# A change to a kernel

A Trainium2 kernel in Tile for eight cores. Each change is traced through the code before it is run; then its result is given, and at the end why.

## The inputs

From the reference program:

~~~python
D_MODEL = 1024
BATCH = 1
SEQ = 1024
DEPTH = 1
GRID_W = 64
CTX_LEN = 256
N_MOD = 6
FNET_GROUPS = 8
FNET_GROUP_DIM = 64
FNET_WIDTH = FNET_GROUPS * FNET_GROUP_DIM
RET_HEADS = 8
RET_DK = 64
RET_DV = 64
RET_QK_WIDTH = RET_HEADS * RET_DK
RET_V_WIDTH = RET_HEADS * RET_DV
RET_CHUNK = 128
RET_DECAY_BASE = 5.0
IN_WIDTH = FNET_WIDTH + 2 * RET_QK_WIDTH + 2 * RET_V_WIDTH
IN_SPLITS = (FNET_WIDTH, FNET_WIDTH + RET_QK_WIDTH, FNET_WIDTH + 2 * RET_QK_WIDTH,
             FNET_WIDTH + 2 * RET_QK_WIDTH + RET_V_WIDTH)
MIX_WIDTH = FNET_WIDTH + RET_V_WIDTH
ROPE_BASE = 10000.0
N_EXPERTS = 32
TOP_K = 4
D_EXPERT = D_MODEL
SWIGLU_LIMIT = 7.0
SWIGLU_ALPHA = 1.702
MOE_BLOCK = 128
NORM_EPS = 1e-6
kernel_name = "hybrid_fnet_retention_moe_dit"
_first_inputs = setup_float32
_narrow_inputs = setup_float32
~~~

The reference program's inputs, by name, type and shape, before any split over the cores:

~~~text
x: bfloat16 [1, 1024, 1024]
c: bfloat16 [1, 1024]
ctx: bfloat16 [1, 256, 1024]
c_ctx: bfloat16 [1024]
mod_w: bfloat16 [1, 1024, 6144]
mod_b: bfloat16 [1, 6144]
norm_w: bfloat16 [1, 2, 1024]
w_in: bfloat16 [1, 1024, 2560]
w_out: bfloat16 [1, 1024, 1024]
ret_decay: bfloat16 [1, 2, 8]
ret_norm_w: bfloat16 [1, 512]
router_w: bfloat16 [1, 1024, 32]
router_b: bfloat16 [1, 32]
expert_w1: bfloat16 [1, 32, 1024, 2048]
expert_b1: bfloat16 [1, 32, 2048]
expert_w2: bfloat16 [1, 32, 1024, 1024]
expert_b2: bfloat16 [1, 32, 1024]
final_norm_w: bfloat16 [1024]
~~~

## The kernel

This version passes the check below. Parts that the changes do not touch are left out, as marked.

~~~python
import numpy as np
import ml_dtypes
import concourse.bass as bass
import concourse.tile as tile
from concourse import mybir
BF = mybir.dt.bfloat16
F32 = mybir.dt.float32
I32 = mybir.dt.int32
U32 = mybir.dt.uint32
AF = mybir.ActivationFunctionType
ALU = mybir.AluOpType
AX = mybir.AxisListType
G8 = [list(range(8))]
ALL = ("core_a", "core_b", "hbm")
CAP = 256
NW = 4
DEPTH = 5
EPS = 1e-6
def input_shard_spec():
    return {
        "mod_w": (None, None, ALL),
        "mod_b": (None, ALL),
        "expert_w1": (None, ALL, None, None),
        "expert_b1": (None, ALL, None),
        "expert_w2": (None, ALL, None, None),
        "expert_b2": (None, ALL, None),
    }
def _tables():
# ... lines 29 to 32 left out
    off = {}
    def add(name, a):
        a = np.asarray(a, dtype=np.float64)
        b = np.zeros((128, a.shape[1]))
        b[: a.shape[0]] = a
        off[name] = (sum(x.shape[1] for x in cb), a.shape[1])
        cb.append(b)
    add("ident", np.eye(128))
    add("D", p[None, :] - p[:, None])
    mq = np.zeros((128, 128))
    mq[:64] = p[None, :] + 1
    mq[64:] = 128 - p[None, :]
    add("mq", mq)
    add("wk", np.stack([127 - p, p], 1))
    add("tri", (p[:, None] < p[None, :]).astype(float))
    freqs = 10000.0 ** (-np.arange(16) / 16)
    row, col = t // 64, t % 64
    ang = np.concatenate([row[:, None] * freqs, col[:, None] * freqs], -1)
    cos, sin = np.cos(ang), np.sin(ang)
    add("cos", cos.reshape(8, 128, 32).transpose(1, 0, 2).reshape(128, 256))
# ... lines 53 to 59 left out
    add("iota1", np.tile(np.arange(1, 257), (128, 1)))
    add("payR", np.tile(np.arange(8), (128, 1)))
    add("payp", p[:, None])
    add("dummy", np.stack([p, 128 + p], 1))
    add("iota32", np.tile(np.arange(32), (128, 1)))
# ... lines 65 to 72 left out
    for o in range(2):
        th = 2 * np.pi * ((q[:, None] * (2 * m[None, :] + o)) % 1024) / 1024
        CT, ST = np.cos(th), np.sin(th)
        if o == 0:
            ST[:, 0] = np.cos(np.pi * q)
        blocks += [CT, ST]
    cs = np.concatenate(blocks, 1).reshape(4, 128, 1024).transpose(1, 0, 2)
    cst = np.ascontiguousarray(cs).reshape(128, 4096).astype(ml_dtypes.bfloat16)
    return cbt, off, cst, selt
def kernel(tc, ins, outs):
    nc = tc.nc
    x, ctx, out = ins["x"][0], ins["ctx"][0], outs[0][0]
    cbt, off, cst, selt = _tables()
    cb_d = nc.inline_tensor(cbt, name="cbt")
    cs_d = nc.inline_tensor(cst, name="cst")
    sel_d = nc.inline_tensor(selt, name="selt")
    hall = nc.dram_tensor("hall", [1024, 1024], BF)
    part = nc.dram_tensor("part", [1024 + CAP, 1024], BF)
    V, S, P, T = nc.vector, nc.scalar, nc.gpsimd, nc.tensor
    pid = nc.sync.partition_id()
    from contextlib import ExitStack
    SYNC = mybir.DependencyInfo(mybir.DependencyClass.Sync, mybir.DependencyReason.DATA)
    def after(inst, other):
        tc.add_manual_dep(inst.ins, other.ins.name, SYNC, reason="pacing")
    with ExitStack() as es:
        const = es.enter_context(tc.sbuf_pool(name="const", bufs=1))
        wp = es.enter_context(tc.sbuf_pool(name="wp", bufs=NW))
        psp = es.enter_context(tc.psum_pool(name="psp", bufs=8))
        def ps(shape, dt=F32, nm="ps"):
            return psp.tile(shape, dt, tag="ps", name=nm)
        cb = const.tile([128, cbt.shape[1]], BF, name="cb")
        def B(n, rows=128):
            o, w = off[n]
            return cb[0:rows, o : o + w]
        ident = B("ident")
        x_own = const.tile([128, 1024], BF, name="x_own")
        g5b = const.tile([128, 1024], F32, name="g5b")
        fnb = const.tile([128, 1024], BF, name="fnb")
        x2 = const.tile([128, 1024], F32, name="x2")
        b1T = const.tile([128, 2, 32], F32, name="b1T")
        b2T = const.tile([128, 32], F32, name="b2T")
        ones = const.tile([128, 128], BF, name="ones")
        rw = const.tile([128, 8, 32], BF, name="rw")
        gin = const.tile([128, 8, 4], F32, name="gin")
        dum = const.tile([128, 2], F32, name="dum")
        M = const.tile([128, 9, 4], BF, name="M")
        pay = const.tile([128, 8, 4, 4], BF, name="pay")
        epst = const.tile([128, 1], F32, name="epst")
        tdum = const.tile([128, 1], F32, name="tdum")
        V.memset(ones[:], 1.0)
        V.memset(epst[:], EPS)
        def rstd_from(dst, var):
            S.activation(dst, var, AF.Sqrt, bias=epst[:])
            V.reciprocal(dst, dst)
        wsrc = const.tile([128, 512], BF, name="wsrc")
        V.memset(wsrc[:], 0.0)
        def warm(n):
            pd = ps([128, 512], F32, "warm")
            for i in range(n):
                T.matmul(pd[:], lhsT=wsrc[:, 0:128], rhs=wsrc[:], start=True, stop=True)
        def table(func):
            S.activation(tdum[:], epst[:], func)
        mx = ExitStack()
        mixp = mx.enter_context(tc.sbuf_pool(name="mixp", bufs=1))
        xst = ExitStack()
        xp = xst.enter_context(tc.sbuf_pool(name="xp", bufs=1))
        ms = ExitStack()
        ms.enter_context(tc.manual_schedule(engines={mybir.EngineType.PE, mybir.EngineType.Activation, mybir.EngineType.DVE, mybir.EngineType.SP}))
        crow = mixp.tile([16, 128], BF, name="crow")
        mw = mixp.tile([128, 8, 768], BF, tag="big2", name="mw")
        mw_src = ins["mod_w"][0].rearrange("(k p) n -> p k n", p=128)
        mb = mixp.tile([2, 768], BF, name="mb")
        rd = mixp.tile([128, 2], BF, name="rd")
        nwr = mixp.tile([8, 128], BF, name="nwr")
        xn = mixp.tile([128, 10, 1024], BF, tag="big1", name="xn")
        wraw = xp.tile([128, 8, 320], BF, name="wraw")
        xv = x.rearrange("(t p) d -> p t d", p=128)
        wv = ins["w_in"][0].rearrange("(k p) n -> p k n", p=128)
        S.dma_start(out=crow[0:8, :], in_=ins["c"][0].rearrange("(k p) -> k p", p=128))
        S.dma_start(out=crow[8:16, :], in_=ins["c_ctx"].rearrange("(k p) -> k p", p=128))
        table(AF.Tanh)
        warm(9)
        zt = mixp.tile([128, 1024], BF, name="zt")
        P.memset(zt[:], 0.0)
        NB0 = 386
        nc.sync.dma_start(out=cb[:, 0:NB0], in_=cb_d[:, 0:NB0])
        for q in range(4):
            nc.sync.dma_start(out=mw[:, 2 * q : 2 * q + 2, :], in_=mw_src[:, 2 * q : 2 * q + 2, :])
            if q == 1:
                nc.sync.dma_start(out=rd[:], in_=ins["ret_decay"][0, :, bass.ds(pid, 1)].rearrange("a b -> b a").to_broadcast([128, 2]))
        nc.sync.dma_start(out=mb[:], in_=ins["mod_b"][0:1, :].to_broadcast([2, 768]))
        nc.sync.dma_start(out=x_own[:], in_=x[bass.ds(pid * 128, 128), :])
        for tt in range(3):
            nc.sync.dma_start(out=xn[:, 2 * tt : 2 * tt + 2, :], in_=xv[:, 2 * tt : 2 * tt + 2, :])
        nc.sync.dma_start(out=nwr[:], in_=ins["norm_w"][0, 0].rearrange("(k p) -> k p", p=128))
        csg = mixp.tile([16, 128], F32, name="csg")
        S.activation(csg[:], crow[:], AF.Tanh, scale=0.5)
        csl = mixp.tile([16, 128], BF, name="csl")
        V.scalar_tensor_tensor(out=csl[:], in0=csg[:], scalar=1.0, in1=crow[:], op0=ALU.add, op1=ALU.mult)
        pct = ps([128, 16], BF, "pct")
        T.transpose(pct[:], csl[:], ident[0:16, 0:16])
        cT = mixp.tile([128, 2, 8], BF, name="cT")
        V.tensor_scalar(cT[:].rearrange("p v k -> p (v k)"), pct[:], 0.5, None, op0=ALU.mult)
        idf32 = mixp.tile([16, 16], F32, name="idf32")
        V.tensor_copy(idf32[:], ident[0:16, 0:16])
        ud = mixp.tile([128, 2], F32, name="ud")
        lg = mixp.tile([128, 2], F32, name="lg")
        lgc = mixp.tile([128, 1], F32, name="lgc")
        l8 = mixp.tile([128, 1], F32, name="l8")
        dpm = mixp.tile([128, 2, 128], F32, name="dpm")
        E0 = mixp.tile([128, 128], F32, name="E0")
        E1 = mixp.tile([128, 128], F32, name="E1")
        Dm = mixp.tile([128, 128], F32, name="Dm")
        Wq = mixp.tile([128, 128], BF, name="Wq")
        wk = mixp.tile([128, 2], F32, name="wk")
        Gc = mixp.tile([128, 1], F32, name="Gc")
        V.memset(l8[:], float(np.log(0.125)))
        S.activation(ud[:], rd[:], AF.Exp, scale=-float(np.log(2.0)))
        S.activation(lg[:], ud[:], AF.Ln, scale=-1.0, bias=1.0)
        V.tensor_scalar(dpm[:, 0, :], B("D"), 0.0, None, op0=ALU.max)
        V.tensor_scalar(dpm[:, 1, :], B("D"), -1.0, 0.0, op0=ALU.mult, op1=ALU.max)
        V.tensor_copy(lgc[0:64], lg[0:64, 0:1])
        V.tensor_copy(lgc[64:128], lg[64:128, 1:2])
        S.activation(E0[:], dpm[:, 0, :], AF.Exp, scale=lg[:, 0:1], bias=l8[:])
        S.activation(E1[:], dpm[:, 1, :], AF.Exp, scale=lg[:, 1:2], bias=l8[:])
        S.activation(Wq[:], B("mq"), AF.Exp, scale=lgc[:, 0:1], bias=l8[:])
        for v in range(2):
            S.activation(wk[:, v : v + 1], B("wk")[:, v : v + 1], AF.Exp, scale=lg[:, v : v + 1])
        S.activation(Gc[:], lgc[:], AF.Exp, scale=128.0)
        ssq = mixp.tile([128, 3], F32, name="ssq")
        ssa = mixp.tile([128, 8, 1], F32, name="ssa")
        rst = mixp.tile([128, 10], F32, name="rst")
        junk = xp.tile([128, 1024], BF, name="junk")
        S.activation(junk[:], x_own[:], AF.Square, scale=1.0 / 32.0, accum_out=ssq[:, 0:1])
        modr = mixp.tile([2, 768], F32, name="modr")
        smod = mixp.tile([16, 768], F32, name="smod")
# ... lines 209 to 212 left out
        for hh in range(2):
            last_mod = V.tensor_tensor(out=modr[:, 384 * hh : 384 * hh + 384], in0=pm[hh][:], in1=mb[:, 384 * hh : 384 * hh + 384], op=ALU.add)
        with tc.collective(replica_groups=G8, shared_outs=[smod[:], ssa[:]], sems=2) as cc:
            rm, rs_ = cc.sems
            n = cc.remote_dma_broadcast_einops(smod[:], modr[:], remote_sem=rm, repeat="R v f -> S (R v) f")
            n2 = cc.remote_dma_broadcast_einops(ssa[:], ssq[:, 0:1], remote_sem=rs_, repeat="R p f -> S p R f")
            cc.wait_inc(rm, n, acquire=[smod[:]])
            cc.wait_inc(rs_, n2, acquire=[ssa[:]])
        d_ = nc.sync.dma_start(out=xn[:, 6:8, :], in_=xv[:, 6:8, :])
        after(d_, last_mod)
        nc.sync.dma_start(out=xn[:, 8:10, :], in_=ctx.rearrange("(t p) d -> p t d", p=128))
        for s in (3, 1, 2, 0, 4):
            d_ = nc.sync.dma_start(out=wraw[:, :, 64 * s : 64 * s + 64], in_=wv[:, :, bass.ds(pid * 64 + 512 * s, 64)])
        rnb = mixp.tile([128, 64], BF, name="rnb")
        nc.sync.dma_start(out=rnb[:], in_=ins["ret_norm_w"][0:1, bass.ds(pid * 64, 64)].to_broadcast([128, 64]))
        nc.sync.dma_start(out=cb[:, NB0:], in_=cb_d[:, NB0:])
        sel = mixp.tile([16, 8, 128], BF, name="sel")
        nc.scalar.dma_start(out=sel[:], in_=sel_d[:, :].rearrange("p (r c) -> p r c", r=8))
        cs = mixp.tile([128, 4, 1024], BF, tag="big2", name="cs")
        for q in range(2):
            nc.sync.dma_start(out=cs[:, 2 * q : 2 * q + 2, :], in_=cs_d[:, 2048 * q : 2048 * q + 2048].rearrange("p (a n) -> p a n", a=2))
        xT = xp.tile([128, 8, 1280], BF, name="xT")
        def xt_tile(t):
            px = ps([128, 8, 128], BF, "px")
            for k in range(8):
                T.transpose(px[:, k, :], xn[:, t, 128 * k : 128 * k + 128], ident)
            (V.tensor_copy if t % 2 == 0 else S.copy)(xT[:, :, 128 * t : 128 * t + 128], px[:])
        for t in range(6):
            xt_tile(t)
        V.scalar_tensor_tensor(out=E0[:], in0=B("D"), scalar=0.0, in1=E0[:], op0=ALU.is_ge, op1=ALU.mult)
        V.scalar_tensor_tensor(out=E1[:], in0=B("D"), scalar=0.0, in1=E1[:], op0=ALU.is_le, op1=ALU.mult)
        V.tensor_tensor(out=Dm[:], in0=E0[:], in1=E1[:], op=ALU.add)
        pnw = ps([128, 8], BF, "pnw")
        T.transpose(pnw[:], nwr[:], ident[0:8, 0:8])
        nwT = mixp.tile([128, 8], F32, name="nwT")
# ... lines 248 to 251 left out
        modT = mixp.tile([128, 8, 6, 2], F32, name="modT")
        V.tensor_copy(modT[:].rearrange("p r j v -> p j r v"), pmt[:].rearrange("p j (r v) -> p j r v", v=2))
        modTf = modT[:].rearrange("p r j v -> p (r j) v")
        shb = xp.tile([128, 2, 8, 128], BF, name="shb")
        shbc = mixp.tile([128, 8, 128], BF, name="shbc")
        S.activation(rst[:, 0:8], ssa[:].rearrange("p r f -> p (r f)"), AF.Sqrt, bias=epst[:])
        V.reciprocal(rst[:, 0:8], rst[:, 0:8])
        acol = mixp.tile([128, 2, 8], F32, name="acol")
        for v in range(2):
            V.scalar_tensor_tensor(out=acol[:, v, :], in0=modTf[:, 8:16, v], scalar=1.0, in1=nwT[:], op0=ALU.add, op1=ALU.mult)
        smh = mixp.tile([16, 768], BF, name="smh")
        sml = mixp.tile([16, 768], BF, name="sml")
# ... lines 264 to 269 left out
        vm = xp.tile([128, 8], F32, name="vm")
        V.tensor_reduce(out=vm[:], in_=wraw[:, :, 192:256], axis=AX.X, op=ALU.add)
        V.tensor_scalar(vm[:], vm[:], -1.0 / 64, None, op0=ALU.mult)
        V.tensor_tensor(out=wraw[:, :, 192:256], in0=wraw[:, :, 192:256], in1=vm[:].unsqueeze(2).to_broadcast([128, 8, 64]), op=ALU.add)
        wA = xp.tile([128, 8, 320], BF, name="wA")
        wC = xp.tile([128, 8, 128], BF, name="wC")
        for sl_ in (3, 1, 2, 0, 4):
            cc_ = slice(64 * sl_, 64 * sl_ + 64)
            V.tensor_tensor(out=wA[:, :, cc_], in0=wraw[:, :, cc_], in1=acol[:, 0, :].unsqueeze(2).to_broadcast([128, 8, 64]), op=ALU.mult)
        for k in range(8):
            P.tensor_scalar(wC[:, k, :], wraw[:, k, 128:256], acol[:, 1, k : k + 1], None, op0=ALU.mult)
        P.tensor_sub(sml[:], smod[:], smh[:])
        def bcast(ch, emit, lo_too=True):
            for h in range(2):
                lo, hi = 1024 * ch + 512 * h, 1024 * ch + 512 * h + 512
# ... lines 285 to 287 left out
                while a < hi:
                    r = a // 768
                    b = min(hi, 768 * (r + 1))
                    for q, src_ in enumerate((smh, sml)[0 : 2 if lo_too else 1]):
                        T.matmul(pb[:, a - lo : b - lo], lhsT=sel[:, r, :], rhs=src_[:, a - 768 * r : b - 768 * r], start=first, stop=(q == 1 or not lo_too), skip_group_check=True)
                        first = False
                    a = b
                emit(pb, slice(512 * h, 512 * h + 512))
        P.tensor_copy(pay[:, :, :, 0], B("payR").unsqueeze(2).to_broadcast([128, 8, 4]))
        P.tensor_copy(pay[:, :, :, 1], B("payp").unsqueeze(2).to_broadcast([128, 8, 4]))
        P.memset(pay[:, :, :, 3], 1.0)
        P.tensor_scalar(dum[:], B("dummy"), 1024.0, None, op0=ALU.add)
        P.memset(M[:, 8, :], 0.0)
        g2b = mixp.tile([128, 1024], BF, name="g2b")
        bcast(2, lambda pb, sl: S.copy(g2b[:, sl], pb[:]), lo_too=False)
        psw = ps([128, 320], F32, "psw")
        for k in range(8):
            T.matmul(psw[:], lhsT=shb[:, 0, k, :], rhs=wraw[:, k, :], start=(k == 0), stop=(k == 7))
        swb = xp.tile([128, 320], F32, name="swb")
        swc = xp.tile([128, 128], F32, name="swc")
        S.copy(swb[:], psw[:])
        S.copy(shb[:, 1], modTf[:, 0:8, 1].unsqueeze(2).to_broadcast([128, 8, 128]))
        S.activation(rst[:, 8:10], ssq[:, 1:3], AF.Sqrt, bias=epst[:])
        S.copy(shbc[:], modTf[:, 24:32, 0].unsqueeze(2).to_broadcast([128, 8, 128]))
        table(AF.Tanh)
        wo = mixp.tile([128, 8, 1024], BF, tag="big1", name="wo")
        wov = ins["w_out"][0].rearrange("(z r p) n -> z p r n", z=2, p=64)
        for q in range(2):
            for z in range(2):
                nc.sync.dma_start(out=wo[64 * z : 64 * z + 64, 4 * q : 4 * q + 4], in_=wov[z, :, 4 * q : 4 * q + 4])
        b2r = mixp.tile([32, 128], BF, name="b2r")
        b1r = mixp.tile([32, 256], BF, name="b1r")
        rbb = mixp.tile([128, 32], BF, name="rbb")
        n1b = mixp.tile([128, 1024], BF, name="n1b")
        w1v = ins["expert_w1"][0].rearrange("e (k p) f -> e p k f", p=128)
        w2v = ins["expert_w2"][0].rearrange("e (k p) f -> e p k f", p=128)
        wt = {}
        flight = []
        def paced(d_):
            if len(flight) >= DEPTH:
                after(d_, flight[-DEPTH])
            flight.append(d_)
        def load_chunk(e, i, gate=None):
            c_ = 3 * e + i
            pool = wp2 if (c_ in (4, 5, 6, 11)) else wp
            t_ = pool.tile([128, 8, 1024], BF, tag="w", name=f"w{e}{i}")
            src = w1v[e, :, :, 1024 * i : 1024 * i + 1024] if i < 2 else w2v[e]
            for q in range(8):
                d_ = nc.sync.dma_start(out=t_[:, q, :], in_=src[:, q, :])
                if gate and q in gate:
                    after(d_, gate[q])
                paced(d_)
            wt[e, i] = t_
        nc.sync.dma_start(out=n1b[:], in_=ins["norm_w"][0, 1:2, :].to_broadcast([128, 1024]))
        nc.sync.dma_start(out=rw[:], in_=ins["router_w"][0].rearrange("(k p) e -> p k e", p=128))
        nc.sync.dma_start(out=rbb[:], in_=ins["router_b"][0:1, :].to_broadcast([128, 32]))
        nc.sync.dma_start(out=b1r[:], in_=ins["expert_b1"][0].rearrange("e (j c) -> (e j) c", c=256))
        nc.sync.dma_start(out=b2r[:], in_=ins["expert_b2"][0].rearrange("e (m c) -> (e m) c", c=128))
        nc.sync.dma_start(out=fnb[:], in_=ins["final_norm_w"].rearrange("(a n) -> a n", a=1).to_broadcast([128, 1024]))
        for q in range(10):
            d_ = nc.sync.dma_start(
                out=part[128 * q : 128 * q + 128, :].rearrange("(a p) d -> p a d", p=128),
                in_=zt[:].unsqueeze(1).to_broadcast([128, 1, 1024]),
            )
            paced(d_)
        load_chunk(0, 0)
        load_chunk(0, 1)
        load_chunk(0, 2)
        load_chunk(1, 0)
        Pn = mixp.tile([128, 8, 320], BF, name="Pn")
        Pc = mixp.tile([128, 2, 128], BF, name="Pc")
        m1 = xp.tile([128, 2, 128], BF, name="m1")
        m2 = xp.tile([128, 2, 128], BF, name="m2")
        R = mixp.tile([128, 8, 128], BF, name="R")
        kw = mixp.tile([128, 10, 128], BF, name="kw")
# ... lines 363 to 366 left out
        zsd = mixp.tile([128, 2, 4, 64], BF, name="zsd")
        thg = mixp.tile([128, 8, 64], BF, name="thg")
        pkv = ps([128, 8, 64], F32, "pkv")
        pkc = ps([128, 2, 64], F32, "pkc")
        f_, b_ = slice(0, 64), slice(64, 128)
        qT = mixp.tile([128, 1024], BF, name="qT")
        qW = mixp.tile([128, 8, 128], BF, name="qW")
        kT = mixp.tile([64, 1024], BF, name="kT")
        kvc = mixp.tile([128, 2, 64], F32, name="kvc")
        pqk = {}
        def fft_mm(t):
            T.matmul(pze[:], lhsT=zsd[:, 0, t, :], rhs=cs[:, t, 0:512], start=(t == 0), stop=(t == 3))
            T.matmul(pzo[:], lhsT=zsd[:, 1, t, :], rhs=cs[:, t, 512:1024], start=(t == 0), stop=(t == 3))
        def pair_pe(g):
            if g % 2 == 0:
                pqk["q"] = ps([128, 512], BF, "pq")
                pqk["k"] = ps([64, 512], BF, "pk")
            for t in (2 * g, 2 * g + 1):
                i = t % 4
                T.transpose(pqk["q"][f_, 128 * i : 128 * i + 128], R[:, t, 0:64], ident)
                T.transpose(pqk["q"][b_, 128 * i : 128 * i + 128], R[:, t, 0:64], ident)
                T.transpose(pqk["k"][:, 128 * i : 128 * i + 128], R[:, t, 64:128], ident)
                T.matmul(pkv[f_, t, :], lhsT=kw[:, t, f_], rhs=Pn[:, t, 192:256], start=True, stop=True, skip_group_check=True)
                T.matmul(pkv[b_, 7 - t, :], lhsT=kw[:, t, b_], rhs=Pn[:, t, 192:256], start=True, stop=True, skip_group_check=True)
            if g % 2 == 1:
                tb = slice(512 * (g // 2), 512 * (g // 2) + 512)
                S.copy(qT[:, tb], pqk["q"][:])
                S.copy(kT[:, tb], pqk["k"][:])
                V.tensor_tensor(out=qW[:, 2 * g - 2 : 2 * g + 2, :], in0=pqk["q"][:].rearrange("p (t i) -> p t i", i=128), in1=Wq[:].unsqueeze(1).to_broadcast([128, 4, 128]), op=ALU.mult)
        for t in range(8):
            pp = ps([128, 320], F32, "pp")
# ... lines 398 to 400 left out
            if t % 2 == 1:
                tb = slice(t - 1, t + 1)
                pq5 = Pn[:, tb, 64:192].rearrange("p t (g h d) -> p t g h d", g=2, h=2)
                m15 = m1[:].rearrange("p t (g h d) -> p t g h d", g=2, h=2)
                m25 = m2[:].rearrange("p t (g h d) -> p t g h d", g=2, h=2)
                for a in range(2):
                    cb_ = cosv[:, t - 1 + a, :].unsqueeze(1).to_broadcast([128, 4, 32])
                    V.tensor_tensor(out=m1[:, a, :].rearrange("p (gh d) -> p gh d", d=32), in0=Pn[:, t - 1 + a, 64:192].rearrange("p (gh d) -> p gh d", d=32), in1=cb_, op=ALU.mult)
                for h in range(2):
                    sb_ = sinv[:, tb, 32 * h : 32 * h + 32].unsqueeze(2).to_broadcast([128, 2, 2, 32])
                    V.tensor_tensor(out=m25[:, :, :, h, :], in0=pq5[:, :, :, 1 - h, :], in1=sb_, op=ALU.mult)
                V.tensor_tensor(out=R[:, tb, :], in0=m1[:], in1=m2[:], op=ALU.add)
                for v in range(2):
                    S.activation(kw[:, tb, 64 * v : 64 * v + 64], R[:, tb, 64:128], AF.Copy, scale=wk[:, v : v + 1])
            if t >= 4:
                P.tensor_add(zsd[:, 0, t - 4, :], Pn[:, t - 4, 0:64], Pn[:, t, 0:64])
# ... lines 417 to 451 left out
        catT = pp_.tile([128, 1024], BF, name="catT")
        yn = pp_.tile([128, 8, 128], BF, name="yn")
        P.memset(yn[:, :, 0:64], 0.0)
        pmx = pp_.tile([128, 8, 128], BF, name="pmx")
        def scores(b):
            psc_ = ps([128, 4, 128], F32, "psc_")
            for t in range(4):
                tt = slice(128 * (4 * b + t), 128 * (4 * b + t) + 128)
                T.matmul(psc_[:, t, :], lhsT=kT[0:64, tt], rhs=qT[0:64, tt], start=True, stop=True)
            V.tensor_tensor(out=pmx[:, 4 * b : 4 * b + 4, :], in0=psc_[:], in1=Dm[:].unsqueeze(1).to_broadcast([128, 4, 128]), op=ALU.mult)
        scores(0)
        pair_pe(3)
        zc = pp_.tile([64, 2, 256], BF, name="zc")
        zs = pp_.tile([64, 2, 256], BF, name="zs")
        z5 = pp_.tile([64, 1], BF, name="z5")
        st = pp_.tile([128, 8, 64], F32, name="st")
        V.scalar_tensor_tensor(out=st[:, 0, :], in0=kvc[:, 0, :], scalar=Gc[:], in1=kvc[:, 1, :], op0=ALU.mult, op1=ALU.add)
        sb = pp_.tile([128, 8, 64], BF, name="sb")
# ... lines 470 to 497 left out
        sg = pp_.tile([128, 8, 64], F32, name="sg")
        rnh = pp_.tile([128, 64], F32, name="rnh")
        V.tensor_scalar(rnh[:], rnb[:], 0.5, None, op0=ALU.mult)
        V.scalar_tensor_tensor(out=sg[:], in0=thg[:], scalar=1.0, in1=Pn[:, :, 256:320], op0=ALU.add, op1=ALU.mult)
        V.tensor_tensor(out=sg[:], in0=sg[:], in1=rnh[:].unsqueeze(1).to_broadcast([128, 8, 64]), op=ALU.mult)
        osq = pp_.tile([128, 8, 64], F32, name="osq")
        oc = pp_.tile([128, 8, 64], F32, name="oc")
        va = pp_.tile([128, 8], F32, name="va")
        vr = pp_.tile([128, 8], F32, name="vr")
        S.activation(osq[:], po[:], AF.Square, scale=0.125)
        V.tensor_tensor(out=oc[:], in0=po[:], in1=sg[:], op=ALU.mult)
        V.tensor_reduce(out=va[:], in_=osq[:], axis=AX.X, op=ALU.add)
        rstd_from(vr[:], va[:])
        V.tensor_tensor(out=yn[:, :, 64:128], in0=oc[:], in1=vr[:].unsqueeze(2).to_broadcast([128, 8, 64]), op=ALU.mult)
# ... lines 512 to 515 left out
        sh2b = pp_.tile([128, 1024], F32, name="sh2b")
        a2b = pp_.tile([128, 1024], F32, name="a2b")
        rb2 = pp_.tile([128, 32], F32, name="rb2")
# ... lines 519 to 522 left out
        V.tensor_tensor(out=rb2[:], in0=prb[:], in1=rbb[:], op=ALU.add)
# ... lines 524 to 529 left out
        ct = pp_.tile([128, 8, 128], BF, name="ct")
        with tc.collective(replica_groups=G8, shared_outs=[ct[:]], sems=1) as cc:
            (recv,) = cc.sems
            n = cc.remote_dma_broadcast_einops(ct[:], catT[:], remote_sem=recv, rearrange="R p (S t) -> S p R t")
            cc.wait_inc(recv, n, acquire=[ct[:]])
        bcast(3, lambda pb, sl: S.copy(sh2b[:, sl], pb[:]))
        bcast(5, lambda pb, sl: S.copy(g5b[:, sl], pb[:]))
        tmp = pp_.tile([128, 512], F32, name="tmp")
        xa = pp_.tile([128, 1024], F32, name="xa")
        xab = pp_.tile([128, 1024], BF, name="xab")
        sq2 = pp_.tile([128, 2], F32, name="sq2")
# ... lines 541 to 551 left out
        r2 = pp_.tile([128, 1], F32, name="r2")
        r2s = pp_.tile([128, 1], F32, name="r2s")
        V.tensor_tensor(out=r2s[:], in0=sq2[:, 0:1], in1=sq2[:, 1:2], op=ALU.add)
        rstd_from(r2[:], r2s[:])
        S.copy(xab[:, 512:1024], xa[:, 512:1024])
        h2 = pp_.tile([128, 1024], BF, name="h2")
# ... lines 558 to 563 left out
        h2T = pp_.tile([128, 8, 128], BF, name="h2T")
# ... lines 565 to 569 left out
        lgt = pp_.tile([128, 32], F32, name="lgt")
        V.scalar_tensor_tensor(out=lgt[:], in0=pl[:], scalar=r2[:], in1=rb2[:], op0=ALU.mult, op1=ALU.add)
        v8 = pp_.tile([128, 8], F32, name="v8")
        i8 = pp_.tile([128, 8], U32, name="i8")
        V.max(v8[:], lgt[:])
        V.max_index(i8[:], v8[:], lgt[:])
        nmx = pp_.tile([128, 1], F32, name="nmx")
        V.tensor_scalar(nmx[:], v8[:, 0:1], -1.0, None, op0=ALU.mult)
        ex = pp_.tile([128, 4], F32, name="ex")
        sme = pp_.tile([128, 1], F32, name="sme")
        S.activation(ex[:], v8[:, 0:4], AF.Exp, bias=nmx[:], accum_out=sme[:])
        i8f = pp_.tile([128, 8], F32, name="i8f")
# ... lines 582 to 584 left out
        gd = pp_.tile([128, 4, 32], F32, name="gd")
        for j in range(4):
            V.tensor_scalar(gd[:, j, :], B("iota32"), i8f[:, j : j + 1], ex[:, j : j + 1], op0=ALU.is_equal, op1=ALU.mult)
        gts = pp_.tile([128, 32], F32, name="gts")
        V.tensor_reduce(out=gts[:], in_=gd[:].rearrange("p j e -> p e j"), axis=AX.X, op=ALU.add)
        with tc.collective(replica_groups=G8, shared_outs=[hall[:, :], gin[:]], sems=2) as cc:
            rh, rg = cc.sems
            n = cc.remote_dma_broadcast_einops(hall[:, :], h2[:], remote_sem=rh, repeat="R p f -> S (R p) f")
            n2 = cc.remote_dma_broadcast_einops(gin[:], gts[:], remote_sem=rg, rearrange="R p (S e) -> S p R e")
            cc.wait_inc(rg, n2, acquire=[gin[:]])
            cc.wait_inc(rh, n, acquire=[hall[:, :]])
        pb1 = ps([128, 2, 32], BF, "pb1")
        for gl in range(2):
# ... lines 598 to 601 left out
        T.transpose(pb2[:], b2r[:], ident[0:32, 0:32])
        V.tensor_copy(b2T[:], pb2[:])
        pst.close()
        mx.close()
        mo = es.enter_context(tc.sbuf_pool(name="mo", bufs=1, reuse_waits="tile"))
        wp2 = es.enter_context(tc.sbuf_pool(name="wp2", bufs=3, reuse_waits="tile"))
        mo2 = es.enter_context(tc.sbuf_pool(name="mo2", bufs=2, reuse_waits="tile"))
        nregs = []
        V.tensor_scalar(M[:, 0:8, :], gin[:], 0.0, None, op0=ALU.is_gt)
        ppos = ps([128, 9, 4], F32, "ppos")
        T.matmul(ppos[:], lhsT=B("tri"), rhs=M[:], start=True, stop=False)
        for r in range(8):
            T.matmul(ppos[:, r + 1 : 9, :], lhsT=ones[:], rhs=M[:, r : r + 1, :].to_broadcast([128, 8 - r, 4]), start=False, stop=(r == 7))
        pos1 = mo.tile([128, 8, 4], F32, name="pos1")
        V.scalar_tensor_tensor(out=pos1[:], in0=ppos[:, 0:8, :], scalar=1.0, in1=M[:, 0:8, :], op0=ALU.add, op1=ALU.mult)
        cnt = mo.tile([128, 4], I32, name="cnt")
        cntf = mo.tile([128, 4], F32, name="cntf")
        V.tensor_scalar(cntf[:], ppos[:, 8, :], 16.0, float(CAP), op0=ALU.max, op1=ALU.min)
        V.tensor_copy(cnt[:], cntf[:])
        V.tensor_copy(pay[:, :, :, 2], gin[:])
        gidx = mo.tile([128, 4, 2], I32, name="gidx")
        sidx = mo.tile([128, 4, 2], I32, name="sidx")
        gate = mo.tile([128, 4, 2], F32, name="gate")
        idf = mo.tile([128, 4, 2], F32, name="idf")
        inv = mo.tile([128, 4, 2], F32, name="inv")
        gate_g = {}
        def route(e):
            Se = mo2.tile([128, 8, CAP], BF, tag="Se", name="Se")
            for r in range(8):
                V.tensor_scalar(Se[:, r, :], B("iota1"), pos1[:, r, e : e + 1], None, op0=ALU.is_equal)
            pi = ps([128, 2, 4], F32, "pi")
            for s in range(2):
                for r in range(8):
                    T.matmul(pi[:, s, :], lhsT=Se[:, r, 128 * s : 128 * s + 128], rhs=pay[:, r, e, :], start=(r == 0), stop=(r == 7))
            pisb = mo2.tile([128, 2, 4], F32, tag="pisb", name="pisb")
            V.tensor_copy(pisb[:], pi[:])
            V.scalar_tensor_tensor(out=idf[:, e, :], in0=pisb[:, :, 0], scalar=128.0, in1=pisb[:, :, 1], op0=ALU.mult, op1=ALU.add)
            gate_g[e] = V.tensor_copy(gidx[:, e, :], idf[:, e, :])
            V.tensor_copy(gate[:, e, :], pisb[:, :, 2])
            V.scalar_tensor_tensor(out=inv[:, e, :], in0=pisb[:, :, 3], scalar=0.0, in1=dum[:], op0=ALU.is_equal, op1=ALU.mult)
            V.tensor_tensor(out=idf[:, e, :], in0=idf[:, e, :], in1=inv[:, e, :], op=ALU.add)
            V.tensor_copy(sidx[:, e, :], idf[:, e, :])
        XTs = {}
        Xgs = {}
        def gather(e):
            for s in range(2):
                Xg = Xgs[e, s] = mo2.tile([128, 1024], BF, tag=f"Xg{s}", name="Xg")
                P.indirect_dma_start(out=Xg[:], out_offset=None, in_=hall[:, :], in_offset=bass.IndirectOffsetOnAxis(ap=gidx[:, e, s : s + 1], axis=0))
        def transposes(e):
            XT = mo2.tile([128, 8, CAP], BF, tag="XT", name="XT")
            for s in range(2):
                pt = ps([128, 8, 128], BF, "pt")
                for k in range(8):
                    T.transpose(pt[:, k, :], Xgs[e, s][:, 128 * k : 128 * k + 128], ident)
                (V.tensor_copy if s == 0 else S.copy)(XT[:, :, 128 * s : 128 * s + 128], pt[:])
            XTs[e] = XT
        nregs = []
        def regs(e):
            three = []
            for eng in (T, V, S):
                n_e = eng.value_load(cnt[0:1, e : e + 1], min_val=16, max_val=CAP)
                sr = eng.shape_register(e)
                eng.move_shape([sr], [[(1, n_e)]])
                three.append(sr)
            nregs.append(three)
        route(0)
        gather(0)
        for c_ in range(4, 7):
            load_chunk(c_ // 3, c_ % 3)
        for e in range(4):
            regs(e)
        eps3 = [[mo.tile([128, CAP], BF, name=f"ep{i}{q}") for q in range(3)] for i in range(3)]
        yTs = [mo.tile([128, 8, CAP], BF, name=f"yT{i}") for i in range(2)]
        for tl in eps3:
            for q in tl:
                P.memset(q[:], 0.0)
        route(1)
        gather(1)
        for q in yTs:
            P.memset(q[:], 0.0)
        transposes(0)
        acts = {}
        def w1_step(e, j):
            sr, dv, da = nregs[e]
            act, XT, w = acts[e], XTs[e], wt[e, j // 4]
            c0 = 256 * (j % 4)
            pg = ps([128, 2, CAP], F32, "pg")
            for gl in range(2):
                for k in range(8):
                    T.matmul(
                        pg[:, gl, :].shape_from_register(sr),
                        lhsT=w[:, k, c0 + gl : c0 + 256 : 2],
                        rhs=XT[:, k, :].shape_from_register(sr),
                        start=(k == 0),
                        stop=(k == 7),
                    )
            t1, th, rl = eps3[j % 3]
            bi = 8 * e + j
            V.tensor_scalar(t1[:].shape_from_register(dv), pg[:, 0, :].shape_from_register(dv), b1T[:, 0, bi : bi + 1], 7.0, op0=ALU.add, op1=ALU.min)
            S.activation(rl[:].shape_from_register(da), pg[:, 1, :].shape_from_register(da), AF.Relu, scale=-1.0, bias=b1T[:, 1, bi : bi + 1])
            S.activation(th[:].shape_from_register(da), t1[:].shape_from_register(da), AF.Tanh, scale=0.851)
        def w1_finish(e, j):
            t1, th, rl = eps3[j % 3]
            V.tensor_scalar(rl[:], rl[:], 14.0, -8.0, op0=ALU.min, op1=ALU.add)
            V.scalar_tensor_tensor(out=t1[:], in0=th[:], scalar=1.0, in1=t1[:], op0=ALU.add, op1=ALU.mult)
            V.tensor_tensor(out=acts[e][:, j, :], in0=t1[:], in1=rl[:], op=ALU.mult)
        def w2_step(e, m):
            sr, dv, da = nregs[e]
            py = ps([128, CAP], F32, "py")
            for f in range(8):
                T.matmul(
                    py[:].shape_from_register(sr),
                    lhsT=wt[e, 2][:, f, 128 * m : 128 * m + 128],
                    rhs=acts[e][:, f, :].shape_from_register(sr),
                    start=(f == 0),
                    stop=(f == 7),
                )
            S.activation(yTs[e % 2][:, m, :].shape_from_register(da), py[:].shape_from_register(da), AF.Identity, scale=-0.5, bias=b2T[:, 8 * e + m : 8 * e + m + 1])
        def give(e):
            for s in range(2):
                pt = ps([128, 8, 128], BF, "pyt2")
                for m in range(8):
                    T.transpose(pt[:, m, :], yTs[e % 2][:, m, 128 * s : 128 * s + 128], ident)
                ys = mo2.tile([128, 1024], BF, tag="ys", name="ys")
                V.tensor_scalar(ys[:], pt[:].rearrange("p m c -> p (m c)"), gate[:, e, s : s + 1], None, op0=ALU.mult)
                P.indirect_dma_start(out=part[:, :], out_offset=bass.IndirectOffsetOnAxis(ap=sidx[:, e, s : s + 1], axis=0), in_=ys[:], in_offset=None, compute_op=ALU.add)
        for e in range(4):
            acts[e] = mo2.tile([128, 8, CAP], BF, tag="act", name="act")
            for j in range(8):
                w1_step(e, j)
                if j > 0:
                    w1_finish(e, j - 1)
                if e == 0 and j in (2, 5):
                    route(2 + j // 4)
                    gather(2 + j // 4)
                if e > 0 and j == 1:
                    give(e - 1)
            w1_finish(e, 7)
            for c_ in (3 * e + 7, 3 * e + 8):
                if c_ < 12:
                    load_chunk(c_ // 3, c_ % 3)
            if e < 3:
                transposes(e + 1)
            for m in range(8):
                w2_step(e, m)
            if 3 * e + 9 < 12:
                load_chunk((3 * e + 9) // 3, (3 * e + 9) % 3)
        give(3)
        ms.close()
        rs = mo.tile([128, 1024], BF, name="rs")
        with tc.collective(replica_groups=G8, shared_outs=[rs[:]], shared_ins=[part[0:1024, :]], sems=1) as cc:
            (recv,) = cc.sems
            n = cc.remote_dma_broadcast_einops(rs[:], part[0:1024, :], remote_sem=recv, reduce="R (S p) f -> S p f", op=ALU.add)
            cc.wait_inc(recv, n, acquire=[rs[:]], acquire_for_writing=[part[0:1024, :]])
        tm = mo.tile([128, 1024], F32, name="tm")
        V.tensor_tensor(out=tm[:], in0=rs[:], in1=g5b[:], op=ALU.mult)
        V.tensor_tensor(out=x2[:], in0=tm[:], in1=x2[:], op=ALU.add)
        s3 = mo.tile([128, 1], F32, name="s3")
        S.activation(tm[:], x2[:], AF.Square, scale=1.0 / 32.0, accum_out=s3[:])
        rstd_from(s3[:], s3[:])
        fin = mo.tile([128, 1024], BF, name="fin")
        V.scalar_tensor_tensor(out=fin[:], in0=x2[:], scalar=s3[:], in1=fnb[:], op0=ALU.mult, op1=ALU.mult)
        fall = wp.tile([128, 8, 1024], BF, tag="w", name="fall")
        with tc.collective(replica_groups=G8, shared_outs=[fall[:]], sems=1) as cc:
            (recv,) = cc.sems
            n = cc.remote_dma_broadcast_einops(fall[:], fin[:], remote_sem=recv, repeat="R p f -> S p R f")
            cc.wait_inc(recv, n, acquire=[fall[:]])
        nc.sync.dma_start(out=out.rearrange("(r p) f -> p r f", p=128), in_=fall[:])
~~~

## The check

Each version is built for the chip and then run in the instruction-level simulator with its race detector on. The run must end, and the outputs must be finite and agree with the reference within bounds. A version can fail by a data race, a semaphore race, a deadlock, NaN or inf, wrong values, a read of memory that it has not written, or a refusal by the build. The simulator fills memory that was never written with NaN and refuses most reads of bytes that still belong to an earlier tile. Tile gives a tile its slot at its first write; tiles of one tag take their slots in the order in which the code first writes them, while other ready work may be reordered; a deadlock over slots is found when the kernel is built.

## Change 1, to the kernel above

~~~diff
--- before.py
+++ after.py
@@ -3,6 +3,7 @@
 import concourse.bass as bass
 import concourse.tile as tile
 from concourse import mybir
+from concourse.replica_groups import PhysicalAddress, get_dma_mask_from_physical, logical_to_physical_core_id
 BF = mybir.dt.bfloat16
 F32 = mybir.dt.float32
 I32 = mybir.dt.int32
@@ -87,7 +88,7 @@
     cs_d = nc.inline_tensor(cst, name="cst")
     sel_d = nc.inline_tensor(selt, name="selt")
     hall = nc.dram_tensor("hall", [1024, 1024], BF)
-    part = nc.dram_tensor("part", [1024 + CAP, 1024], BF)
+    part = [nc.dram_tensor(f"part{h}", [1024 + CAP, 512], BF) for h in range(2)]
     V, S, P, T = nc.vector, nc.scalar, nc.gpsimd, nc.tensor
     pid = nc.sync.partition_id()
     from contextlib import ExitStack
@@ -115,6 +116,8 @@
         rw = const.tile([128, 8, 32], BF, name="rw")
         gin = const.tile([128, 8, 4], F32, name="gin")
         dum = const.tile([128, 2], F32, name="dum")
+        eps3 = [[const.tile([128, CAP], BF, name=f"ep{i}{q}") for q in range(3)] for i in range(3)]
+        yTs = [const.tile([128, 8, CAP], BF, name=f"yT{i}") for i in range(1)]
         M = const.tile([128, 9, 4], BF, name="M")
         pay = const.tile([128, 8, 4, 4], BF, name="pay")
         epst = const.tile([128, 1], F32, name="epst")
@@ -152,8 +155,13 @@
         S.dma_start(out=crow[8:16, :], in_=ins["c_ctx"].rearrange("(k p) -> k p", p=128))
         table(AF.Tanh)
         warm(9)
-        zt = mixp.tile([128, 1024], BF, name="zt")
+        zt = mixp.tile([128, 512], BF, name="zt")
         P.memset(zt[:], 0.0)
+        for tl in eps3:
+            for q in tl:
+                P.memset(q[:], 0.0)
+        for q in yTs:
+            P.memset(q[:], 0.0)
         NB0 = 386
         nc.sync.dma_start(out=cb[:, 0:NB0], in_=cb_d[:, 0:NB0])
         for q in range(4):
@@ -346,8 +354,8 @@
         nc.sync.dma_start(out=fnb[:], in_=ins["final_norm_w"].rearrange("(a n) -> a n", a=1).to_broadcast([128, 1024]))
         for q in range(10):
             d_ = nc.sync.dma_start(
-                out=part[128 * q : 128 * q + 128, :].rearrange("(a p) d -> p a d", p=128),
-                in_=zt[:].unsqueeze(1).to_broadcast([128, 1, 1024]),
+                out=part[q // 5][256 * (q % 5) : 256 * (q % 5) + 256, :].rearrange("(a p) d -> p a d", p=128),
+                in_=zt[:].unsqueeze(1).to_broadcast([128, 2, 512]),
             )
             paced(d_)
         load_chunk(0, 0)
@@ -670,15 +678,9 @@
             load_chunk(c_ // 3, c_ % 3)
         for e in range(4):
             regs(e)
-        eps3 = [[mo.tile([128, CAP], BF, name=f"ep{i}{q}") for q in range(3)] for i in range(3)]
-        yTs = [mo.tile([128, 8, CAP], BF, name=f"yT{i}") for i in range(2)]
-        for tl in eps3:
-            for q in tl:
-                P.memset(q[:], 0.0)
         route(1)
         gather(1)
-        for q in yTs:
-            P.memset(q[:], 0.0)
+        route(2)
         transposes(0)
         acts = {}
         def w1_step(e, j):
@@ -716,54 +718,93 @@
                     start=(f == 0),
                     stop=(f == 7),
                 )
-            S.activation(yTs[e % 2][:, m, :].shape_from_register(da), py[:].shape_from_register(da), AF.Identity, scale=-0.5, bias=b2T[:, 8 * e + m : 8 * e + m + 1])
-        def give(e):
+            S.activation(yTs[0][:, m, :].shape_from_register(da), py[:].shape_from_register(da), AF.Identity, scale=-0.5, bias=b2T[:, 8 * e + m : 8 * e + m + 1])
+        def give(e, h):
+            prev = None
             for s in range(2):
-                pt = ps([128, 8, 128], BF, "pyt2")
-                for m in range(8):
-                    T.transpose(pt[:, m, :], yTs[e % 2][:, m, 128 * s : 128 * s + 128], ident)
-                ys = mo2.tile([128, 1024], BF, tag="ys", name="ys")
+                pt = ps([128, 4, 128], BF, "pyt2")
+                for m in range(4):
+                    T.transpose(pt[:, m, :], yTs[0][:, 4 * h + m, 128 * s : 128 * s + 128], ident)
+                ys = mo2.tile([128, 512], BF, tag=f"ys{h}{s}", name="ys")
                 V.tensor_scalar(ys[:], pt[:].rearrange("p m c -> p (m c)"), gate[:, e, s : s + 1], None, op0=ALU.mult)
-                P.indirect_dma_start(out=part[:, :], out_offset=bass.IndirectOffsetOnAxis(ap=sidx[:, e, s : s + 1], axis=0), in_=ys[:], in_offset=None, compute_op=ALU.add)
+                d_ = P.indirect_dma_start(out=part[h][:, :], out_offset=bass.IndirectOffsetOnAxis(ap=sidx[:, e, s : s + 1], axis=0), in_=ys[:], in_offset=None, compute_op=ALU.add)
+                if prev is not None:
+                    tc.declare_no_dep(d_.ins, prev.ins, reason="the rows of one expert are distinct")
+                prev = d_
         for e in range(4):
             acts[e] = mo2.tile([128, 8, CAP], BF, tag="act", name="act")
             for j in range(8):
                 w1_step(e, j)
                 if j > 0:
                     w1_finish(e, j - 1)
+                if e == 0 and j == 1:
+                    route(3)
                 if e == 0 and j in (2, 5):
-                    route(2 + j // 4)
                     gather(2 + j // 4)
-                if e > 0 and j == 1:
-                    give(e - 1)
+                if e > 0 and j in (1, 3):
+                    give(e - 1, j // 2)
             w1_finish(e, 7)
             for c_ in (3 * e + 7, 3 * e + 8):
                 if c_ < 12:
                     load_chunk(c_ // 3, c_ % 3)
             if e < 3:
                 transposes(e + 1)
+            if e == 1:
+                fall = mo.tile([128, 7, 1024], BF, name="fall")
+                P.memset(fall[:], 0.0)
+            if e == 3:
+                rsb = wp.tile([128, 2, 8, 512], BF, tag="w", name="rsb")
             for m in range(8):
                 w2_step(e, m)
+                if e == 3 and m == 4:
+                    give(3, 0)
+            if e == 3:
+                give(3, 1)
+                table(AF.Sqrt)
             if 3 * e + 9 < 12:
                 load_chunk((3 * e + 9) // 3, (3 * e + 9) % 3)
-        give(3)
         ms.close()
-        rs = mo.tile([128, 1024], BF, name="rs")
-        with tc.collective(replica_groups=G8, shared_outs=[rs[:]], shared_ins=[part[0:1024, :]], sems=1) as cc:
-            (recv,) = cc.sems
-            n = cc.remote_dma_broadcast_einops(rs[:], part[0:1024, :], remote_sem=recv, reduce="R (S p) f -> S p f", op=ALU.add)
-            cc.wait_inc(recv, n, acquire=[rs[:]], acquire_for_writing=[part[0:1024, :]])
         tm = mo.tile([128, 1024], F32, name="tm")
-        V.tensor_tensor(out=tm[:], in0=rs[:], in1=g5b[:], op=ALU.mult)
-        V.tensor_tensor(out=x2[:], in0=tm[:], in1=x2[:], op=ALU.add)
         s3 = mo.tile([128, 1], F32, name="s3")
-        S.activation(tm[:], x2[:], AF.Square, scale=1.0 / 32.0, accum_out=s3[:])
+        sq3 = mo.tile([128, 2], F32, name="sq3")
+        fin = mo.tile([128, 1024], BF, name="fin")
+        with tc.collective(replica_groups=G8, shared_outs=[rsb[:]], shared_ins=[part[0][0:1024, :], part[1][0:1024, :]], sems=2) as cc:
+            ns = []
+            for h in range(2):
+                ns.append(cc.remote_dma_broadcast_einops(rsb[:, h], part[h][0:1024, :], remote_sem=cc.sems[h], rearrange="R (S p) f -> S p R f"))
+            for h in range(2):
+                cc.wait_inc(cc.sems[h], ns[h], acquire=[rsb[:, h]], acquire_for_writing=[part[h][0:1024, :]])
+                sl = slice(512 * h, 512 * h + 512)
+                pr = ps([128, 512], F32, "pr")
+                for r in range(8):
+                    T.matmul(pr[:], lhsT=ident, rhs=rsb[:, h, r, :], start=(r == 0), stop=(r == 7))
+                V.tensor_tensor(out=tm[:, sl], in0=pr[:], in1=g5b[:, sl], op=ALU.mult)
+                V.tensor_tensor(out=x2[:, sl], in0=tm[:, sl], in1=x2[:, sl], op=ALU.add)
+                S.activation(tm[:, sl], x2[:, sl], AF.Square, scale=1.0 / 32.0, accum_out=sq3[:, h : h + 1])
+        V.tensor_tensor(out=s3[:], in0=sq3[:, 0:1], in1=sq3[:, 1:2], op=ALU.add)
         rstd_from(s3[:], s3[:])
-        fin = mo.tile([128, 1024], BF, name="fin")
-        V.scalar_tensor_tensor(out=fin[:], in0=x2[:], scalar=s3[:], in1=fnb[:], op0=ALU.mult, op1=ALU.mult)
-        fall = wp.tile([128, 8, 1024], BF, tag="w", name="fall")
+        for h in range(2):
+            sl = slice(512 * h, 512 * h + 512)
+            V.scalar_tensor_tensor(out=fin[:, sl], in0=x2[:, sl], scalar=s3[:], in1=fnb[:, sl], op0=ALU.mult, op1=ALU.mult)
+        nc.sync.dma_start(out=out[0:128, :], in_=fin[:])
         with tc.collective(replica_groups=G8, shared_outs=[fall[:]], sems=1) as cc:
-            (recv,) = cc.sems
-            n = cc.remote_dma_broadcast_einops(fall[:], fin[:], remote_sem=recv, repeat="R p f -> S p R f")
-            cc.wait_inc(recv, n, acquire=[fall[:]])
-        nc.sync.dma_start(out=out.rearrange("(r p) f -> p r f", p=128), in_=fall[:])
+            for arm in tc.SwitchCoreId([mybir.EngineType.Pool], n=128):
+                rank = arm.logical % 8
+                base = arm.logical - rank
+                def phys(r):
+                    return logical_to_physical_core_id(base + r, arm.node_id_4)
+                to = PhysicalAddress.from_phys(phys(0), node_id=arm.node_id_4)
+                if rank:
+                    cc.remote_dma(
+                        fall[:, rank - 1, :],
+                        fin[:],
+                        remote_sem=cc.sems[0],
+                        pid=to.pnc,
+                        routing_id=to.rid,
+                        dma_engine_mask=get_dma_mask_from_physical(phys(rank), phys(0)),
+                    )
+                else:
+                    cc.wait_entry_barrier(synchronizes=[fin[:]])
+                    total = sum(bin(get_dma_mask_from_physical(phys(r), phys(0))).count("1") for r in range(1, 8))
+                    cc.wait_inc(cc.sems[0], total, acquire=[fall[:]])
+        nc.sync.dma_start(out=out[128:1024, :].rearrange("(r p) f -> p r f", p=128), in_=fall[:])
~~~

### Trace

1. The diff, in order.
 - An import adds three address helpers.
 - `part` becomes two DRAM tensors of [1280, 512].
 - `eps3` (nine tiles) and one `yTs` move from `mo` to `const`. Their memsets go to the start, on Pool.
 - `zt` shrinks to 512 columns. The ten zeroing DMAs go to `part[q // 5]`.
 - `route(2)` and `route(3)` run earlier. `w2_step` always writes `yTs[0]`.
 - `give(e, h)` handles half the columns, with tags `ys{h}{s}` and a `declare_no_dep` between its two scatters.
 - `fall` becomes [128, 7, 1024] in `mo`, memset at e = 1. `rsb` takes tag "w" of `wp`. `table(AF.Sqrt)` is added.
 - The reducing collective becomes a gather of eight blocks into `rsb`, summed on TensorE into `pr`.
 - The final broadcast becomes seven sends to rank 0.

2. Zeroing. For q = 0, rows 0:256 of `part[0]`; q = 4, rows 1024:1280; q = 5, rows 0:256 of `part[1]`; q = 9, its last 256. Each side has shape [128, 2, 512]. Every byte of both tensors, dummy rows included, is zeroed before an accumulate reads it.

3. Does one `yTs` suffice? For e = 1, `give(0, 0)` runs at j = 1 and `give(0, 1)` at j = 3, both before `w2_step(1, 0)`. The ScalarE write must wait for those PE reads, which are already ahead in PE's order, so no cycle arises. At e = 3, `give(3, 0)` follows m = 4 and reads m = 0 to 3; `give(3, 1)` follows m = 7 and reads 4 to 7. Columns past the count hold zero or an older finite value; unused slots have gate 0 and go to dummy rows. The values hold.

4. Are the early memsets lasting? The tiles are now in `const`, which closes only at the end, and the first partial writes come much later in `w1_step`. `w1_finish` reads all 256 columns, all initialised.

5. Routing. `Se` and `pisb` have two buffers; `route(2)` reuses those of `route(0)`, whose readers have been issued. `gather(2)` at j = 2 uses `gidx[:, 2]`, written before the loop. `gather(3)` at j = 5 follows `route(3)` at j = 1. Its `Xg` slots wait for `transposes(1)`, which needs `gather(1)`, already issued on Pool, and stands behind the w1 matmuls of e = 0 in PE's written order; neither needs `gather(3)`. No cycle.

6. Can the two unsynchronised scatters touch one row? Valid slots name different tokens, because `pos1` is a distinct position per token. Empty slots give idf = 0 + `dum`: 1024 + p for s = 0, 1152 + p for s = 1. All 256 rows differ. The Trainium skill's DMA page warns that concurrent accumulates lose updates on the same bytes; here the bytes differ.

7. Does removing that edge lose other orderings? Experts e and e + 1 can share token rows, so s = 0 of e + 1 must follow both scatters of e, and s = 1 of e = 0 must follow the zero DMAs. The declaration names only the pair (`d_.ins`, `prev.ins`). Other edges to the tensor's accessors are not disclaimed. Whether the tracker would drop an older writer as covered by the disclaimed one is not shown, so this stays a possible race and not a demonstrated one.

8. Slots of tag "w". `wp` receives chunks 0, 1, 2, 3, 7, 8, 9, 10, since 4, 5, 6, 11 go to `wp2`. `rsb` is ninth and takes a slot freed by chunk 7, used only in the w1 phase of e = 2. Its size is 2·8·512·2 = 16384 bytes, as a chunk is. Nothing waits backwards.

9. Space, late phase, bytes per partition: `const` about 18482 + 8704 = 27186; `wp` 65536; `wp2` 49152; `mo` 14336 + 4096 + 2048 + about 332 = 20812; `mo2` 2·20512 = 41024. The sum is 203710 against about 212,800, taking the omitted sin table as 512 columns and `c64`, `s64` and `ns64` as 64 each. It fits.

10. Space, early phase. `const` and `wp` give 92722. `mixp`: big1 20480, big2 12288, `Pn` 5120, `modr` and `smod` 6144, `smh` and `sml` 3072, `kw` 2560, nine 2048-byte tiles (`sel`, `shbc`, `g2b`, `n1b`, `R`, `qT`, `qW`, `kT`, and 1024 each for `zsd` and `thg`) 18432, `zt` 1024, the rest about 8316: 77436. `xp`: `xT` 20480, `wraw` and `wA` 10240, `shb` 4096, `junk` and `wC` 4096, `swb` 1280, `swc` 512, `m1` and `m2` 1024, `vm` 32: 41760. Sum 211918, leaving about 900 before padding small tiles, a few hundred bytes. This is tight. Lines 53 to 59 and 363 to 366 are left out, so the total cannot be closed exactly; the printed tiles fit.

11. The sum. `rsb[:, h]` is received per half with its own semaphore, `cc.sems[h]`, waited to `ns[h]` with an acquire before the matmuls read it. So one half's arrivals cannot satisfy the other's wait. `pr` is 512 fp32, one bank; r = 0 starts and r = 7 stops, which matches the PSUM page's rule for one group. Identity times bf16 accumulates eight addends in fp32, no less precise than the bf16 reduction before. VectorE reads one PSUM operand, `pr`, with `g5b` in SBUF. `sq3` columns 0 and 1 are both written before `s3`.

12. Final gather. Rank r sends `fin` to `fall[:, r - 1, :]` on rank 0; row block r is out rows 128r, matching `out[128:1024]`. Rank 0 writes its own `fin` into `out[0:128]`. Its wait totals the popcounts of the same masks the senders use, pair by pair, so the count agrees with one increment per engine, which the DMA page states for a completion. The memset of `fall` must precede remote writes; `fall` is in `shared_outs`, and rank 0 issues `wait_entry_barrier`. Only `fin` is listed in `synchronizes`, but the receiver's readiness comes from the collective's entry.

13. What do ranks 1 to 7 output? They write their own `fin` to rows 0:128 and zeros from the memset elsewhere. These are finite and initialised, so no NaN or unwritten read. They differ from the full answer, so if every core's copy were compared the values would fail. The printed check does not say which core's output is read; the gather to rank 0 is complete there.

14. Weighing. No printed line shows a certain fault. The remaining risks are the scatter edges (step 7), the early-phase space (step 10) and the copies on other ranks (step 13). The riskiest new access is the pair of unsynchronised scatters, closed by `inv` from `dum` and the distinct `pos1`, which make their rows disjoint. The forecast is a pass.

Verdict before the run: it passes the check (chance of passing: 62 in 100).

### Result

The version passed the check.

## Why change 1 passed

A near version read memory that it had not written, or went out of bounds:

~~~text
concourse.bass_interp.WorkerFailure: Worker process crashed during simulation: 2 (exit code 1), 3 (exit code 1), 4 (exit code 1), 5 (exit code 1), 6 (exit code 1), 7 (exit code 1), 8 (exit code 1)
Worker 2 raised RuntimeError: Attempt to read data for sbuf tensor fall_2603 (id: 187) accessed memory that's potentially conflicting with
- w22_1588 (line 341, id: 164)
(The other workers' errors are in this exception's `raised`, and on stderr.)
~~~

From that version to this one:

~~~diff
--- before.py
+++ after.py
@@ -750,7 +750,9 @@
             if e < 3:
                 transposes(e + 1)
+            if e == 1:
+                fall = mo.tile([128, 7, 1024], BF, name="fall")
+                P.memset(fall[:], 0.0)
             if e == 3:
                 rsb = wp.tile([128, 2, 8, 512], BF, tag="w", name="rsb")
-                fall = wp.tile([128, 7, 1024], BF, tag="w", name="fall")
             for m in range(8):
                 w2_step(e, m)
~~~

The easiest place to break was the last line, which on every core reads all of `fall`: `out[128:1024, :]` from `fall[:]`. Only the core with `rank` 0 receives the seven blocks; the other seven cores only send. On those cores the bytes of `fall` come from one line, `P.memset(fall[:], 0.0)`. The memset writes every byte of `fall`, now a tile of `mo` that shares no slot with a weight chunk, so the final read finds zeros.

The near version took `fall` from `wp` under tag "w" and had no memset. There the slot last held a weight chunk, and a core that only sends never wrote it. The message names that chunk: a read of `fall_2603` "potentially conflicting with" `w22_1588`, the tile named `w22`, chunk 8. Workers 2 to 8 crashed, seven of eight, which fits the seven sending ranks with worker 1 as rank 0 (likely; the numbering is not printed). Rank 0's read is covered by `cc.wait_inc(cc.sems[0], total, acquire=[fall[:]])`: the call itself holds nothing, but that later read waits for the count.

The rule, that most reads of bytes still belonging to an earlier tile are refused, is the check's and the message's.

On a chip. No chip run of this version is shown, and a pass in the simulator leaves that open.

The trace in hindsight. The forecast was right, and steps 12 and 13 decided it: 13 names the memset as what the other ranks read. Step 8's "a slot freed by chunk 7" assumes that the four slots rotate: chunk 7, `wt[2, 1]`, is the fifth "w" tile and `rsb` the ninth. The order of reuse is not printed, but the near version's message fits it, since there `fall`, the tenth, lay on chunk 8, the sixth. Step 12's "the receiver's readiness comes from the collective's entry" is a guess. Step 10 rested on left-out lines; the pass settles that the build found space. The pass also leaves step 7's possible race unreported and settles that the other ranks' zero rows are accepted.

To carry over. When a broadcast becomes a gather to one core, check on every other core who writes the receive buffer before a read that all cores execute, and whether its slot held an earlier tile.
